# Two-layer trunk: differential attention, gating, convolution, gated feed-forward, RMS norms

A Trainium2 kernel in Tile, and a series of changes to it. Each change is traced through the code, then its result is given.

The kernel keeps the residual rows in `xr` as two chunks of four 128-row tiles, and each block is a Python list of steps that `run` and `interleave` trace in a chosen order. Weights arrive by DMA, many of them in `raw` tiles, and are split into high and low float32r halves in the eight `whl` slots; TensorE multiplies them in three passes into PSUM banks, and VectorE adds the sums into `xtile(t)`. In the second layer a convolution module is followed by a feed-forward block whose down projection runs as seven passes of a Strassen-type scheme over shared accumulator banks. Residual rows are spilled to DRAM in `xd` and normalised rows in `xnd`, and both are read back later. Tile places every semaphore, and the pool tags `whl`, `raw`, `pm`, `pa` and `big` bound how many tiles may be live together.

## The inputs

The reference program's inputs, by name, type and shape:

~~~text
x: float32 [1, 1024, 1024]
norm_mix_g: float32 [2, 1024]
norm_ffn_g: float32 [2, 1024]
ab_w_in: float32 [1, 1024, 2560]
ab_w_out: float32 [1, 1024, 1024]
diff_lq1: float32 [1, 64]
diff_lk1: float32 [1, 64]
diff_lq2: float32 [1, 64]
diff_lk2: float32 [1, 64]
diff_subln_g: float32 [1, 128]
sg_ln_g: float32 [1, 512]
sg_ln_b: float32 [1, 512]
sg_w: float32 [1, 4, 128, 128]
sg_b: float32 [1, 4, 128]
conv_w_in: float32 [1, 1024, 2048]
conv_b_in: float32 [1, 2048]
conv_dw_w: float32 [1, 31, 1024]
conv_dw_b: float32 [1, 1024]
conv_ln_g: float32 [1, 1024]
conv_ln_b: float32 [1, 1024]
conv_w_out: float32 [1, 1024, 1024]
conv_b_out: float32 [1, 1024]
ffn_w_up: float32 [2, 1024, 5632]
ffn_dw_w: float32 [2, 3, 5632]
ffn_dw_b: float32 [2, 5632]
ffn_w_down: float32 [2, 2816, 1024]
final_norm_g: float32 [1024]
~~~

## The kernel

This version passes the check below. Parts that the changes do not touch are left out, as marked.

~~~python
from contextlib import ExitStack
import numpy as np
import concourse.bass as bass
import concourse.tile as tile
from concourse import mybir
from concourse._compat import with_exitstack
from concourse.masks import make_identity
F32 = mybir.dt.float32
F32R = mybir.dt.float32r
I32 = mybir.dt.int32
BF16 = mybir.dt.bfloat16
AF = mybir.ActivationFunctionType
ALU = mybir.AluOpType
AX = mybir.AxisListType
PSUM = bass.MemoryType.PSUM
DRAM = bass.MemoryType.DRAM
P = 128
S = 1024
D = 1024
NT = S // P
DT = D // P
CH = 512
NCH = S // CH
TPC = CH // P
EPS = 1e-6
HID = 2816
HT = HID // P
CW = 31
PAD = CW - 1
NEG = -1e30
LAMBDA_INIT = 0.2
ROOT_K = 1.0 / (16 * 1.000313 ** 2)
ROOT_MAGIC = float(0x1FBB4F2E)
COL_ENGINES = ((("act", "dve"),) * 2, (("act", "pool"),) * 2)
DOWN_ENGINES = (("act", "pool"), ("act", "pool"))
POOL_TAPS = 7
WRAW = 4
WHL = 8
ROWS = 4
AHEAD0, PRE1, AHEAD1 = (6, 7), 4, (4, 4, 3)
HH = HT // 2
AHEAD = 5
SLOT = {1: 0, 7: 1, 2: 2, 4: 3, 5: 4, 6: 5, 3: 6}
DP = HT // 2
DEPTH = 3
S2 = 5
S4 = 3
YB = 12
@with_exitstack
def trunk_kernel(ctx: ExitStack, tc: tile.TileContext, x, norm_mix_g, norm_ffn_g, ab_w_in, ab_w_out,
# ... lines 51 to 57 left out
    const = ctx.enter_context(tc.tile_pool(name="const", bufs=1))
    big = ctx.enter_context(tc.tile_pool(name="big", bufs=2))
    xpool = ctx.enter_context(tc.tile_pool(name="xpool", bufs=2))
    wraw = ctx.enter_context(tc.tile_pool(name="wraw", bufs=WRAW))
    whl = ctx.enter_context(tc.tile_pool(name="whl", bufs=WHL))
    small = ctx.enter_context(tc.tile_pool(name="small", bufs=3))
    wk = ctx.enter_context(tc.tile_pool(name="wk", bufs=1))
    dram = ctx.enter_context(tc.tile_pool(name="dram", bufs=1, space=DRAM))
    psp = {}
    def open_psum(wide):
# ... lines 68 to 70 left out
        for name, n in (("ps2", wide), ("pa", 2), ("pm", 6 - 2 * wide)):
            psp[name] = psp["ctx"].enter_context(tc.tile_pool(name=f"{name}{wide}", bufs=n, space=PSUM))
    open_psum(1)
    ctx.callback(lambda: psp["ctx"].close())
    def bank():
        return psp["pm"].tile([P, 512], F32, tag="pm", name="bank")
    def sbank():
        return psp["pa"].tile([P, 512], F32, tag="pa", name="sbank")
    def bank2():
        return psp["ps2"].tile([P, 1024], F32, tag="ps2", name="bank2")
    def s2(shape, dt=F32):
        return wk.tile(shape, dt, tag="s2", name="s2", bufs=S2)
    def s4(shape, dt=F32):
        return wk.tile(shape, dt, tag="s4", name="s4", bufs=S4)
    def run(steps):
        for f in steps:
            f()
    def interleave(main, shadow, start=0.0, end=1.0):
        n, k = len(main), 0
        for i, f in enumerate(main):
            f()
            frac = ((i + 1) / n - start) / (end - start)
            while k < len(shadow) and frac > 0 and k < frac * len(shadow):
                shadow[k]()
                k += 1
        run(shadow[k:])
    def spread(steps, n):
        return [g for f in steps for g in [f] + [lambda: None] * (n - 1)]
    ident = const.tile([P, P], F32, name="ident")
    make_identity(nc, ident)
    identr = const.tile([P, P], F32R, name="identr")
    nc.vector.tensor_copy(out=identr, in_=ident)
    def rows_to_cols(dst, loads):
        n = sum(c for _, c in loads)
        st = wk.tile([P, P], F32, tag="rtc", name="rtc", bufs=3)
# ... lines 106 to 119 left out
    def stream(load, engines=(("act", "pool"), ("act", "pool"))):
        raw = wraw.tile([P, 1024], F32, tag="raw", name="raw")
        load(raw)
        halves = []
        for h in range(2):
            hl = whl.tile([P, 2, 512], F32R, tag="whl", name="hl")
# ... lines 126 to 128 left out
    PASSES = ((0, 0), (0, 1), (1, 0))
    def load_gain(ap):
        g = wk.tile([P, D], F32, tag="gain", name="gain", bufs=1)
        nc.sync.dma_start(out=g, in_=ap.partition_broadcast(P))
        return g
    def rstd_of(ss, scale, n, tag, out=None):
        v = [small.tile([P, n], F32, tag=f"{tag}v{i}", name="v") for i in range(2)]
        for vi, k in zip(v, (ROOT_K, 0.25)):
            nc.vector.tensor_scalar(out=vi, in0=ss, scalar1=scale * k, scalar2=EPS * k, op0=ALU.mult, op1=ALU.add)
        y = small.tile([P, n], F32, tag=tag + "y", name="y")
        nc.vector.tensor_scalar(out=y.bitcast(I32), in0=v[0].bitcast(I32), scalar1=0.5, scalar2=ROOT_MAGIC,
                                op0=ALU.mult, op1=ALU.add)
        q = small.tile([P, n], F32, tag=tag + "q", name="q")
        for vi in v:
            nc.vector.reciprocal(out=q, in_=y)
            if n <= 2:
                for k in range(n):
                    nc.vector.scalar_tensor_tensor(out=y[:, k:k + 1], in0=q[:, k:k + 1], scalar=vi[:, k:k + 1],
                                                   in1=y[:, k:k + 1], op0=ALU.mult, op1=ALU.add)
            else:
                nc.vector.tensor_mul(out=q, in0=q, in1=vi)
                nc.vector.tensor_add(out=y, in0=y, in1=q)
        out = y if out is None else out
        nc.vector.reciprocal(out=out, in_=y)
        return out
    def rms_tile(xt, gain, junk, out=None):
        ss = small.tile([P, 1], F32, tag="ss", name="ss")
        nc.scalar.activation(out=junk, in_=xt.rearrange("p (j c) -> p j c", c=P), func=AF.Square, accum_out=ss)
        r = rstd_of(ss, 1.0 / D, 1, "n")
        if out is None:
            out = wk.tile([P, D], F32, tag="xn", name="xn", bufs=1)
        nc.vector.scalar_tensor_tensor(out=out, in0=xt, scalar=r, in1=gain, op0=ALU.mult, op1=ALU.mult)
        return out
    def late_norm_steps(c, gain_ap, dst, spill):
        st = {}
        def factor(t):
            if t % TPC == 0:
                st["gain"] = load_gain(gain_ap)
            nc.sync.dma_start(out=spill[0][t * P:(t + 1) * P, :], in_=xtile(t))
            ss = small.tile([P, 1], F32, tag="ss", name="ss")
            junk = wk.tile([P, D], F32, tag="xn", name="xn", bufs=1)
            nc.scalar.activation(out=junk, in_=xtile(t), func=AF.Square, accum_out=ss)
            st[t] = rstd_of(ss, 1.0 / D, 1, "n", small.tile([P, 1], F32, tag="nr", name="nr", bufs=TPC))
        def rest(t):
            if t % TPC == 0:
                dst[c] = new_big()
            xn = wk.tile([P, D], F32, tag="xn", name="xn", bufs=1)
            nc.vector.scalar_tensor_tensor(out=xn, in0=xtile(t), scalar=st[t], in1=st["gain"], op0=ALU.mult, op1=ALU.mult)
            nc.sync.dma_start(out=spill[1][t * P:(t + 1) * P, :], in_=xn)
            transpose_split(xn, dst[c], t, bank)
        return [[lambda t=t, f=f: f(t) for t in range(c * TPC, (c + 1) * TPC)] for f in (factor, rest)]
    def new_big():
        return big.tile([P, 2, DT, CH], F32R, tag="big", name="big")
    def tok(t):
        return slice((t % TPC) * P, (t % TPC + 1) * P)
    def transpose_split(src, dst, t, half_bank=None):
        if half_bank:
            for h in range(2):
# ... lines 187 to 201 left out
        nc.vector.tensor_sub(out=dst[:, 1, :, tok(t)], in0=psv, in1=hi.bitcast(F32))
    def norm_steps(c, src, gain_ap, dst, in_place=False, hb=None, spill=None):
        def f(t):
            xt = src(t)
            if t % TPC == 0:
                dst["gain"] = load_gain(gain_ap)
                dst[c] = new_big()
            junk = dst[c][:, 0, :, tok(t)]
            if spill is not None:
                nc.sync.dma_start(out=spill[0][t * P:(t + 1) * P, :], in_=xt)
            xn = rms_tile(xt, dst["gain"], junk, xt if in_place else None)
            if spill is not None:
                nc.sync.dma_start(out=spill[1][t * P:(t + 1) * P, :], in_=xn)
            transpose_split(xn, dst[c], t, hb)
        return [lambda t=t: f(t) for t in range(c * TPC, (c + 1) * TPC)]
# ... lines 217 to 220 left out
    def col_steps(load, hT, ts, fin, early=False):
        units = []
        def f(t):
            if t is None or not units:
                units_of()
            if t is None:
                return
            late = [delayed.pop(0)] if len(delayed) >= DEPTH else []
            mm(t, late)
        def units_of():
            for dp in range(DT // 2):
                units.extend(stream(lambda raw: load(raw, dp), COL_ENGINES[dp % 2]))
        def mm(t, late):
            ps = bank()
            n = 0
# ... lines 236 to 247 left out
        def f(raw, dp):
            nc.sync.dma_start(out=raw.rearrange("p (two c) -> p two c", two=2),
                              in_=w[dp * 256:(dp + 1) * 256, c0:c0 + 512].rearrange("(two p) c -> p two c", p=P))
        return f
    def two_cols(w, c0, c1):
        def f(raw, dp):
            rv = raw.rearrange("p (two c) -> p two c", two=2)
            for i, c in enumerate((c0, c1)):
                nc.sync.dma_start(out=rv[:, :, i * 256:(i + 1) * 256],
                                  in_=w[dp * 256:(dp + 1) * 256, c:c + 256].rearrange("(two p) c -> p two c", p=P))
        return f
    def chan_unit(w, ct):
# ... lines 260 to 262 left out
        return [h.rearrange("p s (d c) -> p s d c", c=P) for h in hl]
    def chan_mm(hv, hT, ps=None):
        ps = bank() if ps is None else ps
        n = 0
# ... lines 267 to 271 left out
    xr = {}
    def xtile(t):
        return xr[t // TPC][:, t % TPC, :]
    og = dram.tile([S, D], F32, name="og")
    vd = dram.tile([S, 512], F32, name="vd")
    kd = dram.tile([P, 8, S], F32, name="kd")
    qd = dram.tile([P, 8, 2, S], F32, name="qd")
    xd = [dram.tile([S, D], F32, name=f"xd{l}") for l in range(2)]
    phd = dram.tile([P, HT, 2, S], F32, name="phd")
    pcd = dram.tile([P, HT, 2, CH], F32, name="pcd")
    phs = dram.tile([P, 7, HH, CH], F32, name="phs")
    xnd = dram.tile([S, D], F32, name="xnd")
    M = ExitStack()
    mp = M.enter_context(tc.tile_pool(name="mix", bufs=1))
    hT0 = {}
    def x_load(t):
        xt = mp.tile([P, D], F32, tag="e", name="xt", bufs=3)
# ... lines 289 to 303 left out
    def qk_fin(hp):
        def f(ps, t):
            psv = ps.rearrange("p (a m c) -> p a m c", a=2, c=64)
            tab = mp.tile([P, 2, 2, 64], F32, tag="tab", name="tab", bufs=1)
# ... lines 308 to 318 left out
            rk = mp.tile([P, 4, 2, 64], F32R, tag="held", name="held", bufs=DEPTH + 1)
# ... lines 320 to 322 left out
            def second():
# ... lines 324 to 333 left out
                kst = mp.tile([P, 4, P], F32, tag="sec", name="sec", bufs=1)
# ... lines 335 to 342 left out
    def att_steps(c, h):
        st = {}
        nk = (c + 1) * CH
        def load():
            flush()
            qk = xpool.tile([P, 4096], F32R, tag="x16", name="qk")
            st["k"] = qk[:, 0:2048].rearrange("p (m t) -> p m t", m=2)
            st["q"] = qk[:, 2048:4096].rearrange("p (m b t) -> p m b t", m=2, b=2)
            nc.sync.dma_start(out=st["k"][:, :, :nk].bitcast(F32), in_=kd[:, 2 * h:2 * h + 2, :nk])
            nc.sync.dma_start(out=st["q"].bitcast(F32), in_=qd[:, 2 * h:2 * h + 2, :, c * CH:(c + 1) * CH])
            st["v"] = []
            for u in range(c + 1):
                vh = mp.tile([P, TPC, P], F32, tag="vh", name="vh", bufs=2)
                nc.sync.dma_start(out=vh, in_=vd[u * CH:(u + 1) * CH, h * P:(h + 1) * P].rearrange("(t p) e -> p t e", p=P))
                st["v"].append(vh)
            st["o"] = mp.tile([P, TPC, P], F32, tag="o4", name="o4", bufs=1)
            st["ss"] = small.tile([P, TPC], F32, tag="ss4", name="ss4")
        def unit(i):
# ... lines 361 to 364 left out
            L = (i + 1) * P
# ... lines 366 to 368 left out
            sm = small.tile([P, 2], F32, tag="sm", name="sm")
            nm = small.tile([P, 2], F32, tag="nm", name="nm")
            sc = None
            for m in range(2):
# ... lines 373 to 387 left out
                if nh == 2 or m == 1:
                    for mm in ((m,) if nh == 2 else (0, 1)):
                        if nh == 2 or mm == 0:
                            et = mp.tile([P, S], F32, tag="e", name="e", bufs=3)
# ... lines 392 to 396 left out
            rs = small.tile([P, 2], F32, tag="rs", name="rs")
            nc.vector.reciprocal(out=rs, in_=sm)
            cf = small.tile([P, 1], F32, tag="cf", name="cf")
# ... lines 400 to 403 left out
            aT = mp.tile([P, S], F32, tag="aT", name="aT", bufs=1)
# ... lines 405 to 425 left out
    def gate_fin(j):
        st = {}
        def f(ps, t):
            if t == 0:
                lngb = mp.tile([P, 2, 256], F32, tag="lngb", name="lngb", bufs=1)
                nc.sync.dma_start(out=lngb[:, 0, :], in_=sg_ln_g[0, j * 256:(j + 1) * 256].partition_broadcast(P))
                nc.sync.dma_start(out=lngb[:, 1, :], in_=sg_ln_b[0, j * 256:(j + 1) * 256].partition_broadcast(P))
                st["gb"] = lngb
            lngb = st["gb"]
            mv = small.tile([P, 2, 2], F32, tag="mv4", name="mv4", bufs=2)
            uz = mp.tile([P, 512], F32, tag="held", name="held", bufs=DEPTH + 1)
            nc.scalar.activation(out=uz, in_=ps, func=AF.Gelu_apprx_tanh)
            zn = uz[:, 256:512]
            for g in range(2):
                bs = small.tile([P, 6], F32, tag="bst", name="bst")
                nc.vector.bn_stats(out=bs, in_=zn[:, g * P:(g + 1) * P])
                nc.vector.bn_aggr(out=mv[:, g, :], in_=bs)
            r = rstd_of(mv[:, :, 1], 1.0, 2, "z")
            for g in range(2):
                zg = zn[:, g * P:(g + 1) * P]
                nc.vector.tensor_scalar(out=zg, in0=zg, scalar1=mv[:, g, 0:1], scalar2=r[:, g:g + 1],
                                        op0=ALU.subtract, op1=ALU.mult)
            nc.vector.tensor_mul(out=zn, in0=zn, in1=lngb[:, 0, :])
            nc.vector.tensor_add(out=zn, in0=zn, in1=lngb[:, 1, :])
            def second():
                pz = bank()
                for g in range(2):
                    nc.tensor.matmul(pz[:, g * P:(g + 1) * P], lhsT=sgwT[:, j * 2 + g, :], rhs=zn[:, g * P:(g + 1) * P],
                                     start=True, stop=True)
                gt = mp.tile([P, 256], F32, tag="sec", name="sec", bufs=1)
                for g in range(2):
                    nc.vector.scalar_tensor_tensor(out=gt[:, g * P:(g + 1) * P], in0=pz[:, g * P:(g + 1) * P],
                                                   scalar=sgbT[:, j * 2 + g:j * 2 + g + 1], in1=uz[:, g * P:(g + 1) * P],
                                                   op0=ALU.add, op1=ALU.mult)
                nc.sync.dma_start(out=og[t * P:(t + 1) * P, 512 + j * 256:512 + (j + 1) * 256], in_=gt)
            return second
# ... lines 462 to 467 left out
    def og_steps(c):
        def f(t):
            if t % TPC == 0:
                ogT[c] = new_big()
            ot = mp.tile([P, D], F32, tag="e", name="ot", bufs=3)
            nc.sync.dma_start(out=ot, in_=og[t * P:(t + 1) * P, :])
            transpose_split(ot, ogT[c], t)
        return [lambda t=t: f(t) for t in range(c * TPC, (c + 1) * TPC)]
    def out_steps(w, actT, c, prepare, after=None):
        def fin(half):
            def f(ps, t):
                if half == 0 and t % TPC == 0:
                    prepare(c)
                xt = xtile(t)[:, half * 512:(half + 1) * 512]
                nc.vector.tensor_add(out=xt, in0=ps, in1=xt)
                if after:
                    after(xt, half)
            return f
        return [f for half in range(2) for f in col_steps(plain_cols(w, half * 512), actT, range(c * TPC, (c + 1) * TPC), fin(half))]
    dws = []
    def sums(jj, a11, a21, a12, a22):
        sx = wk.tile([P, 2, CH], F32, tag="xn", name="sx", bufs=1)
# ... lines 490 to 504 left out
    def settle():
        while pending:
            pending.pop(0)()
    def part(raw, lo_eng):
        hl = whl.tile([P, 2, 512], F32R, tag="whl", name="hl")
# ... lines 510 to 518 left out
    def ahead_steps(l, hT, js):
        def f(j):
            g = wraw.tile([P, 1024], F32, tag="raw", name="raw")
            nc.sync.dma_start(out=g.rearrange("p (d c) -> p d c", c=P),
                              in_=ffn_w_up[l][:, (HT + j) * P:(HT + j + 1) * P].rearrange("(d p) c -> p d c", p=P))
            pc = s4([P, 2, CH])
            a1, a2 = part(g[:, :512], "pool"), part(g[:, 512:], "pool")
            A, B = bank(), bank()
            product(A, a1, lambda sa, d: hT[0][:, sa, d, :], True, True)
            nc.scalar.copy(out=pc[:, 0, :], in_=A)
            product(B, a2, lambda sa, d: hT[0][:, sa, 4 + d, :], True, True)
            nc.vector.tensor_add(out=pc[:, 1, :], in0=B, in1=pc[:, 0, :])
            nc.sync.dma_start(out=pcd[:, j, :, :], in_=pc)
        return [lambda j=j: f(j) for j in js]
    def head_steps(l, c, hT, js):
        dw, halo, w_up = dws[l], halo1, ffn_w_up[l]
        def up(ct):
            ps = chan_mm(chan_unit(w_up, ct), hT[c])
            y = s2([P, CH])
            nc.scalar.activation(out=y, in_=ps, func=AF.Identity, scale=dw[:, 2, ct:ct + 1], bias=dw[:, 3, ct:ct + 1])
            for k in range(2):
                sh = 2 - k
                nc.vector.scalar_tensor_tensor(out=y[:, sh:], in0=ps[:, :CH - sh], scalar=dw[:, k, ct:ct + 1],
                                               in1=y[:, sh:], op0=ALU.mult, op1=ALU.add)
                if c > 0:
                    nc.vector.scalar_tensor_tensor(out=y[:, :sh], in0=halo[:, ct, k:2], scalar=dw[:, k, ct:ct + 1],
                                                   in1=y[:, :sh], op0=ALU.mult, op1=ALU.add)
            if c < NCH - 1:
                nc.vector.tensor_copy(out=halo[:, ct, :], in_=ps[:, CH - 2:])
            return y
        cur = {}
        def up_g(j):
            cur["g"] = yg = up(HT + j)
            nc.scalar.activation(out=yg, in_=yg, func=AF.Silu)
        def up_a(j):
            ya = up(j)
            nc.vector.tensor_tensor(out=ya, in0=ya, in1=cur["g"], op=ALU.mult)
            if c == 0:
                nc.sync.dma_start(out=phs[:, SLOT[1 + j // HH], j % HH, :], in_=ya)
            elif j < HH:
                cur["v"] = ya
            else:
                jj = j - HH
                old = s4([P, S])
                nc.sync.dma_start(out=old.rearrange("p (i c) -> p i c", i=2), in_=phs[:, 0:3:2, jj, :])
                sums(jj, old[:, :CH], cur["v"], old[:, CH:], ya)
                run(stores)
                stores.clear()
                nc.sync.dma_start(out=phs[:, SLOT[4], jj, :], in_=ya)
                nc.sync.dma_start(out=phs[:, SLOT[7], jj, :], in_=cur["v"])
        return [f for j in js for f in (lambda j=j: up_g(j), lambda j=j: up_a(j))]
    def combos(l, hT, up_pool):
        T = {}
        def f(k):
            if k == 0:
                T["row"] = []
                T[1], T[2] = (xpool.tile([P, 2, 4, CH], F32R, tag="x16", name="t12") for _ in range(2))
                T[3] = up_pool.tile([P, 2, 4, CH], F32R, name="t3")
            xs = []
            for c in range(2):
                t = c * TPC + k
                xt = s4([P, D]) if c else up_pool.tile([P, D], F32, tag="row", name="xa", bufs=ROWS)
                nc.sync.dma_start(out=xt, in_=xnd[t * P:(t + 1) * P, :])
                xs.append(xt)
            xa, xb = xs
            nc.vector.tensor_sub(out=xa[:, :512], in0=xb[:, :512], in1=xa[:, :512])
            nc.vector.tensor_sub(out=xb[:, :512], in0=xb[:, 512:], in1=xb[:, :512])
            nc.vector.tensor_sub(out=xb[:, 512:], in0=xb[:, 512:], in1=xa[:, :512])
            nc.vector.tensor_sub(out=xa[:, 512:], in0=xa[:, 512:], in1=xb[:, 512:])
            for i, src in ((1, xa[:, :512]), (3, xb[:, :512]), (2, xb[:, 512:])):
                turn(src, T[i][:, 0, :, tok(k)], T[i][:, 1, :, tok(k)])
            T["row"].append(xa)
        def turn(src, hi, lo):
            T["n"] = T.get("n", 0) + 1
            ps = (sbank, bank)[T["n"] % 2]()
            for d in range(4):
                nc.tensor.transpose(ps[:, d * P:(d + 1) * P], src[:, d * P:(d + 1) * P], ident)
            psv = ps.rearrange("p (j c) -> p j c", c=P)
            nc.scalar.copy(out=hi, in_=psv)
            nc.vector.tensor_sub(out=lo, in0=psv, in1=hi.bitcast(F32))
# ... lines 599 to 601 left out
    def pair_steps(l, hT, T, js, ahead, up_pool):
        dw, w_up = dws[l], ffn_w_up[l]
        B = {1: lambda sa, d: hT[0][:, sa, d, :], 2: lambda sa, d: hT[0][:, sa, 4 + d, :],
# ... lines 605 to 607 left out
        def row():
            r = up_pool.tile([P, S + 2], F32, tag="row", name="row", bufs=ROWS)
            nc.gpsimd.memset(r[:, :2], 0.0)
            return r
        def conv(r, ct):
            y = bank2()
            nc.scalar.activation(out=y, in_=r[:, 2:], func=AF.Identity, scale=dw[:, 2, ct:ct + 1], bias=dw[:, 3, ct:ct + 1])
            for k in (1, 0):
                nc.vector.scalar_tensor_tensor(out=y, in0=r[:, k:k + S], scalar=dw[:, k, ct:ct + 1], in1=y,
                                               op0=ALU.mult, op1=ALU.add)
            return y
        def f(j):
            g, v = (wraw.tile([P, 1024], F32, tag="raw", name="raw") for _ in range(2))
# ... lines 621 to 625 left out
            rg, rv_, p1 = row(), row(), up_pool.tile([P, CH], F32, tag="p1", name="p1", bufs=2)
            if early:
                nc.sync.dma_start(out=p1, in_=pcd[:, j, 0, :])
                nc.sync.dma_start(out=rg[:, 2:2 + CH], in_=pcd[:, j, 1, :])
            run(stores)
            stores.clear()
            s = s2([P, 512])
            if not early:
                a1 = part(g1, "pool")
# ... lines 635 to 638 left out
            a6 = part(s, "dve")
            nc.gpsimd.tensor_sub(out=s, in0=g2, in1=s)
            a3 = part(s, "pool")
            a7 = part(v1, "pool")
# ... lines 643 to 645 left out
            A, C = bank(), bank()
            p5, u2 = s2([P, CH]), s2([P, CH])
            if not early:
                product(A, a1, B[1], True, False)
# ... lines 650 to 669 left out
            yg = up_pool.tile([P, S], F32, tag="yg", name="yg", bufs=1)
# ... lines 671 to 689 left out
        pair = {}
        return [lambda j=j: f(j) for j in js]
    def down_pair_steps(l, dpool):
        w_dn = ffn_w_down[l]
        W, banks = {}, {}
        ADDS = {5: [(1, 1)], 3: [(0, 1)], 2: [(0, 0)], 1: [(0, 0)], 6: [(0, 1)], 7: [(1, 1)], 4: [(1, 0)]}
        ORDER, QUARTER = (2, 1, 5, 3, 6, 7, 4), {2: (1, 0), 1: (0, 0), 5: (0, 1), 3: (1, 1)}
        def place(jj):
            if jj < 2:
                W[jj] = [wraw.tile([P, 1024], F32, tag="raw", name="w0") for _ in range(2)]
            elif jj == HH - 1:
                W[jj] = [dpool.tile([P, 1024], F32, name=f"wl{i}") for i in range(2)]
            else:
                if (jj - 2) % 4 == 0:
                    W["big"] = big.tile([P, 8, 1024], F32, tag="big", name="wb")
                i = 2 * ((jj - 2) % 4)
                W[jj] = [W["big"][:, i, :], W["big"][:, i + 1, :]]
        def load(n, jj):
            k, h = QUARTER[n]
            dst, r = W[jj][k][:, h * 512:(h + 1) * 512], (k * HH + jj) * P
            pin(nc.sync.dma_start(out=dst, in_=w_dn[r:r + P, h * 512:(h + 1) * 512]))
        def weight(n, jj):
# ... lines 712 to 715 left out
            if n == 5:
                t1 = s2([P, 512])
                nc.vector.tensor_sub(out=t1, in0=b12, in1=b11)
                return t1
# ... lines 720 to 726 left out
        def unit(raw, lo_eng):
            hl = whl.tile([P, 2, 512], F32R, tag="whl", name="hl")
            split_hi_lo(raw, hl[:, 0, :], hl[:, 1, :], lo_eng=lo_eng)
            return hl
        def f(n, js):
            if js[0] == 0 and n == 1:
                banks["a"] = [bank() for _ in range(TPC)]
            if js[0] == 0 and n in (2, 5):
                two = bank2()
                banks["c"] = [sbank(), sbank(), two[:, :512], two[:, 512:]]
            ps, end = banks["c" if n in (2, 5, 3) else "a"], js[-1] == HH - 1
            if n == 2 and js[0] < 5:
                if js[0] == 0:
                    banks["early"] = xpool.tile([P, 8, 512], F32, tag="x16", name="early")
                raw = banks["early"][:, js[0]:js[0] + 2, :]
            else:
                raw = dpool.tile([P, 2, 512], F32, tag="ph", name="ph", bufs=4)
            nc.sync.dma_start(out=raw[:, :len(js), :], in_=phs[:, SLOT[n], js[0]:js[-1] + 1, :])
            us = []
            for i, jj in enumerate(js):
                us.append((unit(weight(n, jj), "dve"), unit(raw[:, i, :], "dve")))
                p = ORDER.index(n) * HH + jj + AHEAD
                if p // HH in (1, 2, 3):
                    load(ORDER[p // HH], p % HH)
            for grp in [us] if end else [[u] for u in us]:
                for k in range(TPC):
                    i, m = 0, 3 * len(grp)
                    for w, a in grp:
                        for sa, sw in PASSES:
                            nc.tensor.matmul(ps[k], lhsT=a[:, sa, k * P:(k + 1) * P], rhs=w[:, sw, :],
                                             start=(n in (5, 2, 1) and js[0] == 0 and i == 0),
                                             stop=(end and n in (3, 2, 4) and i == m - 1), skip_group_check=True)
                            i += 1
                    if end:
                        for r, h in ADDS[n]:
                            xt = xtile(r_tile(n, k))[:, h * 512:(h + 1) * 512]
                            nc.vector.tensor_add(out=xt, in0=ps[k], in1=xt)
        def r_tile(n, k):
            return ADDS[n][0][0] * TPC + k
        groups = [[0]] + [[i, i + 1] for i in range(1, HH, 2)]
        return [lambda n=n, js=js: f(n, js) for n in ORDER for js in groups]
    def down_steps(l, c):
        w_dn = ffn_w_down[l]
        st = {}
        def f(half, dp):
            if dp == 0:
                st["ps"] = [bank() for _ in range(TPC)]
            wd = stream(lambda raw: plain_cols(w_dn, half * 512)(raw, dp), DOWN_ENGINES)
            ph = [whl.tile([P, 2, 512], F32R, tag="whl", name="ph") for _ in range(2)]
            for i in range(2):
                nc.sync.dma_start(out=ph[i].bitcast(F32), in_=phd[:, 2 * dp + i, :, c * CH:(c + 1) * CH])
            if dp == DP - 2:
                st["held"] = (wd, ph)
                return
            held = [(wd, ph)]
            if dp == DP - 1:
                held.insert(0, st["held"])
            for k in range(TPC):
                n, ps = 0, st["ps"][k]
                for wds, phs in held:
                    for i in range(2):
                        for sa, sw in PASSES:
                            nc.tensor.matmul(ps, lhsT=phs[i][:, sa, k * P:(k + 1) * P], rhs=wds[i][:, sw, :],
                                             start=(dp == 0 and n == 0), stop=(dp == DP - 1 and n == 11))
                            n += 1
                if dp == DP - 1:
                    xt = xtile(c * TPC + k)[:, half * 512:(half + 1) * 512]
                    nc.vector.tensor_add(out=xt, in0=ps, in1=xt)
        return [lambda half=half, dp=dp: f(half, dp) for half in range(2) for dp in range(DP)]
    def x_from(src):
        def f(c):
            xr[c] = xpool.tile([P, TPC, D], F32, tag="x16", name="xr")
            nc.sync.dma_start(out=xr[c], in_=src[c * CH:(c + 1) * CH, :].rearrange("(t p) d -> p t d", p=P))
        return f
    def order(l):
        return list(range(HT)) if l == 0 else [j for k in range(HH) for j in (k, HH + k)]
    maskb = mp.tile([P, P], BF16, name="maskb")
    identb = mp.tile([P, P], BF16, name="identb")
    nc.vector.tensor_copy(out=identb, in_=ident)
    mf = wk.tile([P, P], F32, tag="rtc", name="rtc", bufs=3)
    nc.gpsimd.memset(mf, 0.0)
    nc.gpsimd.affine_select(out=mf, in_=mf, compare_op=ALU.is_ge, fill=NEG, base=0,
                            pattern=[[-1, P]], channel_multiplier=1)
    nc.vector.tensor_copy(out=maskb, in_=mf)
# ... lines 811 to 816 left out
    ls = mp.tile([P, 2], F32, name="ls")
    nc.vector.reduce_sum(out=ls, in_=lp, axis=AX.X)
    nc.scalar.activation(out=ls, in_=ls, func=AF.Exp)
    nlam = mp.tile([P, 1], F32, name="nlam")
    nc.vector.tensor_sub(out=nlam, in0=ls[:, 1:2], in1=ls[:, 0:1])
    nc.vector.tensor_scalar_add(out=nlam, in0=nlam, scalar1=-LAMBDA_INIT)
    g08 = mp.tile([P, P], F32, name="g08")
    nc.sync.dma_start(out=g08, in_=diff_subln_g[0].partition_broadcast(P))
    nc.vector.tensor_scalar_mul(out=g08, in0=g08, scalar1=1.0 - LAMBDA_INIT)
    sgwT = mp.tile([P, 4, P], F32, name="sgwT")
    sgbT = mp.tile([P, 4], F32, name="sgbT")
    rows_to_cols(sgbT, [(sg_b[0], 4)])
    for g in range(4):
        st = wk.tile([P, P], F32, tag="rtc", name="rtc", bufs=3)
# ... lines 831 to 836 left out
    cw = const.tile([P, DT, CW], F32, name="cw")
    cb = const.tile([P, 40], F32, name="cb")
    yhalo = const.tile([P, DT, PAD], F32, name="yhalo")
    nc.gpsimd.memset(yhalo, 0.0)
    halo1 = yhalo.rearrange("p c d -> p (c d)")[:, :4 * HT].rearrange("p (c k) -> p c k", k=2)
    for l in range(2):
        dws.append(const.tile([P, 4, 2 * HT], F32, name=f"dw{l}"))
    def const_steps():
        rv = lambda ap: ap.rearrange("(c p) -> c p", p=P)
        def taps(c):
            st = wk.tile([CW, P], F32, tag="rtc", name="rtc", bufs=3)
# ... lines 848 to 870 left out
    def ffn_rest(l, hT, js, ahead, head, late):
        with tc.tile_pool(name=f"up{l}", bufs=1) as up_pool:
# ... lines 873 to 878 left out
            run(pair_steps(l, hT, T, js, ahead, up_pool))
    def ahead_of(l, hT, js, counts):
        js = (js[::2] + js[1::2])[:sum(counts)]
        steps = ahead_steps(l, hT, js)
        return set(js), [steps[sum(counts[:i]):sum(counts[:i + 1])] for i in range(len(counts))]
# ... lines 884 to 889 left out
    C = ExitStack()
    cp = C.enter_context(tc.tile_pool(name="conv", bufs=1))
    def conv_in_steps(c, hT, ys, wide=False):
        def f(ct):
            wa = chan_unit(conv_w_in[0], ct)
            wg = chan_unit(conv_w_in[0], DT + ct)
            y = cp.tile([P, PAD + CH], F32, tag="yb", name="yb", bufs=YB)
            nc.scalar.copy(out=y[:, :PAD], in_=yhalo[:, ct, :])
            two = bank2() if wide else None
            pa = chan_mm(wa, hT[c], two[:, :512] if wide else None)
            pg = chan_mm(wg, hT[c], two[:, 512:] if wide else None)
            sg = s2([P, CH])
            nc.scalar.activation(out=sg, in_=pg, func=AF.Sigmoid, bias=cb[:, 8 + ct:9 + ct])
            nc.vector.scalar_tensor_tensor(out=y[:, PAD:], in0=pa, scalar=cb[:, ct:ct + 1], in1=sg,
                                           op0=ALU.add, op1=ALU.mult)
            if c < NCH - 1:
                nc.scalar.copy(out=yhalo[:, ct, :], in_=y[:, CH:])
            ys.append(y)
        return [lambda ct=ct: f(ct) for ct in range(DT)]
    def dw_steps(ys):
        st = {}
        def begin(ct):
            y = ys[ct]
            st["acc"] = acc = sbank()
            nc.scalar.activation(out=acc, in_=y[:, PAD:], func=AF.Identity, scale=cw[:, ct, PAD:PAD + 1],
                                 bias=cb[:, 16 + ct:17 + ct])
            st["ap"] = ap = cp.tile([P, CH], F32, tag="ap", name="ap", bufs=1)
            nc.scalar.activation(out=ap, in_=y[:, 0:CH], func=AF.Copy, scale=cw[:, ct, 0:1])
        def pool_tap(ct, k):
            pr = cp.tile([P, CH], F32, tag="pr", name="pr", bufs=2)
            nc.scalar.activation(out=pr, in_=ys[ct][:, k:k + CH], func=AF.Copy, scale=cw[:, ct, k:k + 1])
            nc.gpsimd.tensor_add(out=st["ap"], in0=st["ap"], in1=pr)
        def dve_tap(ct, k):
            nc.vector.scalar_tensor_tensor(out=st["acc"], in0=ys[ct][:, k:k + CH], scalar=cw[:, ct, k:k + 1],
                                           in1=st["acc"], op0=ALU.mult, op1=ALU.add)
        def end(ct):
            nc.vector.tensor_tensor(out=ys[ct][:, PAD:], in0=st["acc"], in1=st["ap"], op=ALU.add)
        steps = []
        for ct in range(DT):
            steps.append(lambda ct=ct: begin(ct))
            ptaps = list(range(1, 1 + POOL_TAPS))
            dtaps = list(range(1 + POOL_TAPS, PAD))
            while dtaps or ptaps:
                if ptaps:
                    steps.append(lambda ct=ct, k=ptaps.pop(0): pool_tap(ct, k))
                for _ in range(4):
                    if dtaps:
                        steps.append(lambda ct=ct, k=dtaps.pop(0): dve_tap(ct, k))
            steps.append(lambda ct=ct: end(ct))
        return steps
    def ln_steps(c, ys, acT):
        def f(t):
            if t % TPC == 0:
                acT[c] = new_big()
            ps = bank2()
            bs = small.tile([P, 2, 6], F32, tag="cst2", name="cst2")
            for ct in range(DT):
                nc.tensor.transpose(ps[:, ct * P:(ct + 1) * P], ys[ct][:, PAD + (t % TPC) * P:PAD + (t % TPC + 1) * P], ident)
            for half in range(2):
                nc.vector.bn_stats(out=bs[:, half, :], in_=ps[:, half * 512:(half + 1) * 512])
            mv = small.tile([P, 2], F32, tag="mv", name="mv")
            nc.vector.bn_aggr(out=mv, in_=bs)
            r = rstd_of(mv[:, 1:2], 1.0, 1, "c")
            nb = small.tile([P, 1], F32, tag="nb", name="nb")
            nc.vector.scalar_tensor_tensor(out=nb, in0=mv[:, 0:1], scalar=-1.0, in1=r, op0=ALU.mult, op1=ALU.mult)
            yn = cp.tile([P, D], F32, tag="yn", name="yn", bufs=1)
            nc.scalar.activation(out=yn, in_=ps, func=AF.Identity, scale=r, bias=nb)
            for half in range(2):
                pt = sbank()
                sl = cp.tile([P, 512], F32, tag="sl", name="sl", bufs=1)
                for k in range(4):
                    ct = half * 4 + k
                    nc.tensor.transpose(pt[:, k * P:(k + 1) * P], yn[:, ct * P:(ct + 1) * P], ident)
                for k in range(4):
                    ct = half * 4 + k
                    nc.scalar.activation(out=sl[:, k * P:(k + 1) * P], in_=pt[:, k * P:(k + 1) * P], func=AF.Silu,
                                         scale=cb[:, 24 + ct:25 + ct], bias=cb[:, 32 + ct:33 + ct])
                hs = slice(half * 4, half * 4 + 4)
                split_hi_lo(sl.rearrange("p (c k) -> p c k", k=P), acT[c][:, 0, hs, tok(t)], acT[c][:, 1, hs, tok(t)],
                            lo_eng="dve")
        return [lambda t=t: f(t) for t in range(c * TPC, (c + 1) * TPC)]
    def out_bias(c):
        st = {}
        def f(xt, half):
            if half not in st:
                st[half] = s2([P, 512])
                nc.sync.dma_start(out=st[half], in_=conv_b_out[0, half * 512:(half + 1) * 512].partition_broadcast(P))
            nc.gpsimd.tensor_add(out=xt, in0=xt, in1=st[half])
        return f
    hC, hF1, acT = {}, {}, {}
    ys = [[], []]
    for c in range(NCH):
        x_from(xd[0])(c)
    run(down_steps(0, 0))
    d1 = down_steps(0, 1)
    interleave(d1[:4], norm_steps(0, xtile, norm_mix_g[1], hC, hb=sbank), 0.0, 1.0)
    d1, ci = d1[4:], conv_in_steps(0, hC, ys[0], True)
    run([ci[0], d1[0], ci[1], d1[1]])
    interleave([f for pair in zip(ci[2:], d1[2:8]) for f in pair] + d1[8:], dw_steps(ys[0]), 0.0, 1.0)
    ci = conv_in_steps(1, hC, ys[1])
    run([f for pair in zip(norm_steps(1, xtile, norm_mix_g[1], hC, hb=sbank), ln_steps(0, ys[0], acT)) for f in pair])
    run(ci[:4])
    dws1 = dw_steps(ys[1])
    interleave(out_steps(conv_w_out[0], acT, 0, lambda c: None, out_bias(0)) + ci[4:], dws1[:len(dws1) // 2], 0.0, 1.0)
    js = order(1)
    a1, (ahead1, mid1, late1) = ahead_of(1, hF1, js[PRE1:], AHEAD1)
    interleave(norm_steps(0, xtile, norm_ffn_g[1], hF1, spill=(xd[1], xnd)) +
               head_steps(1, 0, hF1, js[:PRE1]) + ahead1,
               dws1[len(dws1) // 2:] + spread(ln_steps(1, ys[1], acT), 16), 0.0, 0.9)
    nf = late_norm_steps(1, norm_ffn_g[1], hF1, (xd[1], xnd))
    o1 = out_steps(conv_w_out[0], acT, 1, lambda c: None, out_bias(1))
    run(o1[:TPC + 1] + [f for p in zip(o1[TPC + 1:], nf[0]) for f in p] + [mid1[0], nf[0][3]])
    interleave(mid1[1:], nf[1], 0.0, 0.9)
    C.close()
    ffn_rest(1, hF1, js[PRE1:], a1, head_steps(1, 1, hF1, js[:PRE1]), late1)
    def final_steps(c):
        st = {}
        def f(t):
            if t % TPC == 0:
                st["g"] = load_gain(final_norm_g)
            xt = xtile(t)
            junk = wk.tile([P, D], F32, tag="xn", name="xn", bufs=1)
            ss = small.tile([P, 2], F32, tag="sm", name="ss2")
            for h in range(2):
                hs = slice(h * 512, (h + 1) * 512)
                nc.scalar.activation(out=junk[:, hs], in_=xt[:, hs], func=AF.Square, accum_out=ss[:, h:h + 1])
            nc.vector.tensor_add(out=ss[:, 0:1], in0=ss[:, 0:1], in1=ss[:, 1:2])
            halves = [slice(h * 512, (h + 1) * 512) for h in range(2)]
            g = st["g"]
            late = c * TPC + TPC - t
            for h, hs in enumerate(halves):
                if late > 1 or h == 1:
                    eng = nc.vector if late == 1 or (late == 2 and h == 1) else nc.gpsimd
                    eng.tensor_mul(out=xt[:, hs], in0=xt[:, hs], in1=g[:, hs])
            r = rstd_of(ss[:, 0:1], 1.0 / D, 1, "n")
            for h, hs in enumerate(halves):
                if late > 1 or h == 1:
                    nc.scalar.activation(out=xt[:, hs], in_=xt[:, hs], func=AF.Copy, scale=r)
                else:
                    nc.vector.scalar_tensor_tensor(out=xt[:, hs], in0=xt[:, hs], scalar=r, in1=g[:, hs],
                                                   op0=ALU.mult, op1=ALU.mult)
                nc.sync.dma_start(out=out_v[t * P:(t + 1) * P, hs], in_=xt[:, hs])
        return [lambda t=t: f(t) for t in range(c * TPC, (c + 1) * TPC)]
    with tc.tile_pool(name="down", bufs=1) as dpool:
        ds = down_pair_steps(1, dpool)
        k = 5 * len(ds) // 7
        run(ds[:2])
        settle()
        run(stores)
        run(ds[2:4])
        x_from(xd[1])(0)
        run(ds[4:9])
        x_from(xd[1])(1)
        run(ds[9:k])
        interleave(ds[k:], final_steps(0), 0.0, 0.8)
        run(final_steps(1))
_INS = ["x", "norm_mix_g", "norm_ffn_g", "ab_w_in", "ab_w_out", "diff_lq1", "diff_lk1", "diff_lq2", "diff_lk2",
        "diff_subln_g", "sg_ln_g", "sg_ln_b", "sg_w", "sg_b", "conv_w_in", "conv_b_in", "conv_dw_w", "conv_dw_b",
        "conv_ln_g", "conv_ln_b", "conv_w_out", "conv_b_out", "ffn_w_up", "ffn_dw_w", "ffn_dw_b", "ffn_w_down",
        "final_norm_g"]
def rope_tables():
    f = np.float32
    inv = (f(1.0) / (f(10000.0) ** (np.arange(0, 64, 2, dtype=f) / f(64)))).astype(f)
    ang = (np.arange(S, dtype=f)[:, None] * inv[None, :]).astype(f)
    c, s = np.cos(ang).astype(f), np.sin(ang).astype(f)
    cs = np.stack([np.concatenate([c, c], -1), np.concatenate([-s, s], -1)], 1)
    return np.ascontiguousarray(np.stack([cs * f(0.125), cs], 2)).astype(f)
def kernel(**inputs):
# ... lines 1058 to 1061 left out
    for name in _INS:
        a = np.ascontiguousarray(inputs[name])
        arrays[f"in_{name}"] = a
        args.append(nc.dram_tensor(f"in_{name}", a.shape, mybir.dt.from_np(a.dtype), kind="ExternalInput").ap())
    tab = rope_tables()
    arrays["rope_tab"] = tab
    args.append(nc.dram_tensor("rope_tab", tab.shape, F32, kind="ExternalInput").ap())
    args.append(nc.dram_tensor("out_0", (1, S, D), F32, kind="ExternalOutput").ap())
    with tile.TileContext(nc, schedule_with_timeline_sim=True) as tc:
        trunk_kernel(tc, *args)
    r = run_bass_kernel_spmd(nc, [arrays], core_ids=[0])
    return r.results[0]["out_0"]
~~~

## The check

Each version is built for the chip and then run in the instruction-level simulator with its race detector on. The run must end, and the outputs must be finite and agree with the reference within bounds. A version can fail by a data race (a PSUM bank conflict among them), a semaphore race, a deadlock, NaN or inf, wrong values, a read of memory that it has not written, or a refusal by the build. The simulator fills memory that was never written with NaN and refuses most reads of bytes that still belong to an earlier tile. Tile gives a tile its slot at its first write; tiles of one tag take their slots in the order in which the code first writes them, while other ready work may be reordered; a deadlock over slots is found when the kernel is built.

## Change 1, to the kernel above

~~~diff
--- before.py
+++ after.py
@@ -748,6 +748,11 @@
                 p = ORDER.index(n) * HH + jj + AHEAD
                 if p // HH in (1, 2, 3):
                     load(ORDER[p // HH], p % HH)
+            if n == ORDER[-1] and js[-1] == HH - 3:
+                banks["held"] = us
+                return
+            if n == ORDER[-1] and end:
+                us = banks["held"] + us
             for grp in [us] if end else [[u] for u in us]:
                 for k in range(TPC):
                     i, m = 0, 3 * len(grp)
@@ -987,15 +992,29 @@
     run([ci[0], d1[0], ci[1], d1[1]])
     interleave([f for pair in zip(ci[2:], d1[2:8]) for f in pair] + d1[8:], dw_steps(ys[0]), 0.0, 1.0)
     ci = conv_in_steps(1, hC, ys[1])
-    run([f for pair in zip(norm_steps(1, xtile, norm_mix_g[1], hC, hb=sbank), ln_steps(0, ys[0], acT)) for f in pair])
-    run(ci[:4])
+    def soon(steps):
+        with tc.high_priority():
+            run(steps)
+    nm, l0 = norm_steps(1, xtile, norm_mix_g[1], hC, hb=sbank), ln_steps(0, ys[0], acT)
+    co = out_steps(conv_w_out[0], acT, 0, lambda c: None, out_bias(0))
+    nf = late_norm_steps(0, norm_ffn_g[1], hF1, (xd[1], xnd))
+    soon([nm[0], l0[0], nm[1], l0[1]])
+    run(co[:1])
+    soon([nm[2], l0[2]])
+    run(co[1:2])
+    soon([nm[3], l0[3]])
+    run(co[2:4])
     dws1 = dw_steps(ys[1])
-    interleave(out_steps(conv_w_out[0], acT, 0, lambda c: None, out_bias(0)) + ci[4:], dws1[:len(dws1) // 2], 0.0, 1.0)
+    half = len(dws1) // 2
+    f = [lambda k=k: soon([nf[0][k]]) for k in range(TPC)]
+    r = [lambda k=k: soon([nf[1][k]]) for k in range(TPC)]
+    interleave([ci[0], co[2], ci[1], co[3], ci[2], co[4], f[0], ci[3], co[5], f[1], co[6], f[2], co[7], f[3]],
+               dws1[:half // 2], 0.2, 1.0)
+    interleave([f for p in zip(ci[4:], r) for f in p], dws1[half // 2:half], 0.0, 1.0)
     js = order(1)
     a1, (ahead1, mid1, late1) = ahead_of(1, hF1, js[PRE1:], AHEAD1)
-    interleave(norm_steps(0, xtile, norm_ffn_g[1], hF1, spill=(xd[1], xnd)) +
-               head_steps(1, 0, hF1, js[:PRE1]) + ahead1,
-               dws1[len(dws1) // 2:] + spread(ln_steps(1, ys[1], acT), 16), 0.0, 0.9)
+    interleave(head_steps(1, 0, hF1, js[:PRE1]) + ahead1,
+               dws1[half:] + spread(ln_steps(1, ys[1], acT), 16), 0.0, 0.9)
     nf = late_norm_steps(1, norm_ffn_g[1], hF1, (xd[1], xnd))
     o1 = out_steps(conv_w_out[0], acT, 1, lambda c: None, out_bias(1))
     run(o1[:TPC + 1] + [f for p in zip(o1[TPC + 1:], nf[0]) for f in p] + [mid1[0], nf[0][3]])
@@ -1004,35 +1023,31 @@
     ffn_rest(1, hF1, js[PRE1:], a1, head_steps(1, 1, hF1, js[:PRE1]), late1)
     def final_steps(c):
         st = {}
-        def f(t):
+        left, right = slice(0, 512), slice(512, 1024)
+        def square(t, hs):
+            junk = wk.tile([P, 512], F32, tag="s2", name="junk", bufs=S2)
+            ss = small.tile([P, 1], F32, tag="nr", name="fs", bufs=TPC) if hs.start else small.tile([P, 1], F32, tag="ss", name="ss")
+            nc.scalar.activation(out=junk, in_=xtile(t)[:, hs], func=AF.Square, accum_out=ss)
+            return ss
+        def first(t):
             if t % TPC == 0:
                 st["g"] = load_gain(final_norm_g)
+            st[t] = square(t, right)
+            nc.gpsimd.tensor_mul(out=xtile(t)[:, right], in0=xtile(t)[:, right], in1=st["g"][:, right])
+        def second(t):
             xt = xtile(t)
-            junk = wk.tile([P, D], F32, tag="xn", name="xn", bufs=1)
-            ss = small.tile([P, 2], F32, tag="sm", name="ss2")
-            for h in range(2):
-                hs = slice(h * 512, (h + 1) * 512)
-                nc.scalar.activation(out=junk[:, hs], in_=xt[:, hs], func=AF.Square, accum_out=ss[:, h:h + 1])
-            nc.vector.tensor_add(out=ss[:, 0:1], in0=ss[:, 0:1], in1=ss[:, 1:2])
-            halves = [slice(h * 512, (h + 1) * 512) for h in range(2)]
-            g = st["g"]
-            late = c * TPC + TPC - t
-            for h, hs in enumerate(halves):
-                if late > 1 or h == 1:
-                    eng = nc.vector if late == 1 or (late == 2 and h == 1) else nc.gpsimd
-                    eng.tensor_mul(out=xt[:, hs], in0=xt[:, hs], in1=g[:, hs])
-            r = rstd_of(ss[:, 0:1], 1.0 / D, 1, "n")
-            for h, hs in enumerate(halves):
-                if late > 1 or h == 1:
-                    nc.scalar.activation(out=xt[:, hs], in_=xt[:, hs], func=AF.Copy, scale=r)
-                else:
-                    nc.vector.scalar_tensor_tensor(out=xt[:, hs], in0=xt[:, hs], scalar=r, in1=g[:, hs],
-                                                   op0=ALU.mult, op1=ALU.mult)
+            ss = square(t, left)
+            nc.vector.tensor_add(out=ss, in0=ss, in1=st[t])
+            r = rstd_of(ss, 1.0 / D, 1, "n")
+            nc.vector.scalar_tensor_tensor(out=xt[:, left], in0=xt[:, left], scalar=r, in1=st["g"][:, left],
+                                           op0=ALU.mult, op1=ALU.mult)
+            nc.scalar.activation(out=xt[:, right], in_=xt[:, right], func=AF.Copy, scale=r)
+            for hs in (left, right):
                 nc.sync.dma_start(out=out_v[t * P:(t + 1) * P, hs], in_=xt[:, hs])
-        return [lambda t=t: f(t) for t in range(c * TPC, (c + 1) * TPC)]
+        return [[lambda t=t, f=f: f(t) for t in range(c * TPC, (c + 1) * TPC)] for f in (first, second)]
     with tc.tile_pool(name="down", bufs=1) as dpool:
         ds = down_pair_steps(1, dpool)
-        k = 5 * len(ds) // 7
+        n = len(ds) // 7
         run(ds[:2])
         settle()
         run(stores)
@@ -1040,9 +1055,13 @@
         x_from(xd[1])(0)
         run(ds[4:9])
         x_from(xd[1])(1)
-        run(ds[9:k])
-        interleave(ds[k:], final_steps(0), 0.0, 0.8)
-        run(final_steps(1))
+        run(ds[9:5 * n])
+        f0, f1 = final_steps(0), final_steps(1)
+        interleave(ds[5 * n:6 * n], [f for p in zip(*f0) for f in p], 0.0, 0.8)
+        with tc.high_priority():
+            run(f1[0])
+        run(ds[6 * n:])
+        run(f1[1])
 _INS = ["x", "norm_mix_g", "norm_ffn_g", "ab_w_in", "ab_w_out", "diff_lq1", "diff_lk1", "diff_lq2", "diff_lk2",
         "diff_subln_g", "sg_ln_g", "sg_ln_b", "sg_w", "sg_b", "conv_w_in", "conv_b_in", "conv_dw_w", "conv_dw_b",
         "conv_ln_g", "conv_ln_b", "conv_w_out", "conv_b_out", "ffn_w_up", "ffn_dw_w", "ffn_dw_b", "ffn_w_down",
~~~

The change reorders the second layer's norm and convolution steps, some under `tc.high_priority()`, holds one operand group in the last down pass, and splits `final_steps` into right-half and left-half stages. Two things are to be checked: whether each step of `co` runs exactly once and reads its `whl` units before `ci` reuses their slots, and whether `first` reads only right halves of `xtile(t)` that are already complete.

`TPC` is 4, so `co[0]` to `co[3]` are the left-half steps. `run(co[:1])`, `run(co[1:2])` and `run(co[2:4])` execute them; the `interleave` list then names `co[2]` and `co[3]` again. `units_of` filled all `WHL` = 8 slots, and `units` is not empty, so the repeated steps read the same eight tiles.

`ci[0]` precedes the repeated `co[2]`, and its first `hl` waits for one of those slots. They are released only after the repeated matmuls, which write `ps = bank()`. Tag `pm` keeps code order, so that tile comes after `pa` and `pg` of `ci[0]`, also `bank()` tiles because `wide` is False, and their matmuls need the waiting `hl`. The circle is closed; `ci[0]` and `ci[1]` keep the four `raw` slots, so `ci[2]` waits as well. A second fault, sums added twice into `xtile(2)` and `xtile(3)`, is never reached, because slots are resolved when the kernel is built.

`first` is in order: pass 7 adds `(1, 1)` before `f1[0]`, and pass 4 adds only `(1, 0)`.

Verdict: it deadlocks.

Result: the version deadlocked.

~~~text
DeadlockException: Deadlock detected!
Tile raw_12122 (needed by I-12123, InstDMACopy from kernel.py::260) is waiting for a slot of tag 'raw' (without tag= or offset=, a tile's tag is its name) of pool 'wraw' (bufs=4); all of that tag's slots are held by raw_11912, raw_11920, raw_12010, raw_12018.
Tile hl_11914 (needed by I-11915, InstTensorCopy from kernel.py::115) is waiting for a slot of tag 'whl' of pool 'whl' (bufs=8); all of that tag's slots are held by hl_11604, hl_11607, hl_11612, hl_11615, hl_11620, hl_11623, hl_11628, hl_11631.
Tile gain_14114 (needed by I-14115, InstDMACopy from kernel.py::132) is waiting for a slot of tag 'gain' (without tag= or offset=, a tile's tag is its name) of pool 'wk' (bufs=1); all of that tag's slots are held by gain_12269.
[cut]
~~~

## Change 2, to the kernel above

~~~diff
--- before.py
+++ after.py
@@ -589,8 +589,7 @@
                 turn(src, T[i][:, 0, :, tok(k)], T[i][:, 1, :, tok(k)])
             T["row"].append(xa)
         def turn(src, hi, lo):
-            T["n"] = T.get("n", 0) + 1
-            ps = (sbank, bank)[T["n"] % 2]()
+            ps = sbank()
             for d in range(4):
                 nc.tensor.transpose(ps[:, d * P:(d + 1) * P], src[:, d * P:(d + 1) * P], ident)
             psv = ps.rearrange("p (j c) -> p j c", c=P)
~~~

The change makes `turn` in `combos` take every PSUM tile from `sbank()` where it had alternated between `sbank()` and `bank()`. Two things are to be checked: whether both readers of `ps`, the copy to `hi` and the subtraction to `lo`, free a `pa` slot for the next `turn` without a cyclic wait, and whether no other `sbank()` user keeps `pa` slots across `combos`.

`turn` writes `ps` with four 128-column transposes; `nc.scalar.copy(out=hi, in_=psv)` and `nc.vector.tensor_sub(out=lo, in0=psv, in1=hi.bitcast(F32))` then read it. `open_psum` lists `("pa", 2)` for either `wide`. `combos` makes 4 × 3 + 4 = 16 calls, the four being those of `last`, so each call from the third on takes a slot released by an earlier call. `T[1]`, `T[2]` and `T[3]` are allocated once, at `k == 0`, so neither reader asks for another `pa` slot, and the subtraction reads `ps` and the `hi` that the copy wrote. Every wait for a `pa` slot points from a later call to an earlier one, which leaves no cycle.

Of the other users before the last `ffn_rest`, `dw_steps` holds `acc` longest, from `begin` to `end`, and `ln_steps` reads `pt` within its own step. The `run` and `interleave` calls execute these lists, and the `norm_steps` lists with `hb=sbank`, whole, with `run(shadow[k:])` for the remainder, before `C.close()` and the last `ffn_rest`. `head_steps` and `ahead_steps`, which are passed into `ffn_rest`, take `bank()` tiles. `banks["c"]` takes both `pa` slots, but `down_pair_steps` is called after `ffn_rest` returns, so its first writes come behind those of `combos`.

Verdict: it passes the check.

Result: the version passed the check.

## Change 3, to the kernel above

~~~diff
--- before.py
+++ after.py
@@ -748,6 +748,11 @@
                 p = ORDER.index(n) * HH + jj + AHEAD
                 if p // HH in (1, 2, 3):
                     load(ORDER[p // HH], p % HH)
+            if n == ORDER[-1] and js[-1] == HH - 3:
+                banks["held"] = us
+                return
+            if n == ORDER[-1] and end:
+                us = banks["held"] + us
             for grp in [us] if end else [[u] for u in us]:
                 for k in range(TPC):
                     i, m = 0, 3 * len(grp)
@@ -987,15 +992,29 @@
     run([ci[0], d1[0], ci[1], d1[1]])
     interleave([f for pair in zip(ci[2:], d1[2:8]) for f in pair] + d1[8:], dw_steps(ys[0]), 0.0, 1.0)
     ci = conv_in_steps(1, hC, ys[1])
-    run([f for pair in zip(norm_steps(1, xtile, norm_mix_g[1], hC, hb=sbank), ln_steps(0, ys[0], acT)) for f in pair])
-    run(ci[:4])
+    def soon(steps):
+        with tc.high_priority():
+            run(steps)
+    nm, l0 = norm_steps(1, xtile, norm_mix_g[1], hC, hb=sbank), ln_steps(0, ys[0], acT)
+    co = out_steps(conv_w_out[0], acT, 0, lambda c: None, out_bias(0))
+    nf = late_norm_steps(0, norm_ffn_g[1], hF1, (xd[1], xnd))
+    soon([nm[0], l0[0], nm[1], l0[1]])
+    run(co[:1])
+    soon([nm[2], l0[2]])
+    run(co[1:2])
+    soon([nm[3], l0[3]])
+    run(co[2:4])
     dws1 = dw_steps(ys[1])
-    interleave(out_steps(conv_w_out[0], acT, 0, lambda c: None, out_bias(0)) + ci[4:], dws1[:len(dws1) // 2], 0.0, 1.0)
+    half = len(dws1) // 2
+    f = [lambda k=k: soon([nf[0][k]]) for k in range(TPC)]
+    r = [lambda k=k: soon([nf[1][k]]) for k in range(TPC)]
+    interleave(ci[:4] + [co[4], f[0], co[5], f[1], co[6], f[2], co[7], f[3]],
+               dws1[:half // 2], 0.2, 1.0)
+    interleave([f for p in zip(ci[4:], r) for f in p], dws1[half // 2:half], 0.0, 1.0)
     js = order(1)
     a1, (ahead1, mid1, late1) = ahead_of(1, hF1, js[PRE1:], AHEAD1)
-    interleave(norm_steps(0, xtile, norm_ffn_g[1], hF1, spill=(xd[1], xnd)) +
-               head_steps(1, 0, hF1, js[:PRE1]) + ahead1,
-               dws1[len(dws1) // 2:] + spread(ln_steps(1, ys[1], acT), 16), 0.0, 0.9)
+    interleave(head_steps(1, 0, hF1, js[:PRE1]) + ahead1,
+               dws1[half:] + spread(ln_steps(1, ys[1], acT), 16), 0.0, 0.9)
     nf = late_norm_steps(1, norm_ffn_g[1], hF1, (xd[1], xnd))
     o1 = out_steps(conv_w_out[0], acT, 1, lambda c: None, out_bias(1))
     run(o1[:TPC + 1] + [f for p in zip(o1[TPC + 1:], nf[0]) for f in p] + [mid1[0], nf[0][3]])
@@ -1004,35 +1023,31 @@
     ffn_rest(1, hF1, js[PRE1:], a1, head_steps(1, 1, hF1, js[:PRE1]), late1)
     def final_steps(c):
         st = {}
-        def f(t):
+        left, right = slice(0, 512), slice(512, 1024)
+        def square(t, hs):
+            junk = wk.tile([P, 512], F32, tag="s2", name="junk", bufs=S2)
+            ss = small.tile([P, 1], F32, tag="nr", name="fs", bufs=TPC) if hs.start else small.tile([P, 1], F32, tag="ss", name="ss")
+            nc.scalar.activation(out=junk, in_=xtile(t)[:, hs], func=AF.Square, accum_out=ss)
+            return ss
+        def first(t):
             if t % TPC == 0:
                 st["g"] = load_gain(final_norm_g)
+            st[t] = square(t, right)
+            nc.gpsimd.tensor_mul(out=xtile(t)[:, right], in0=xtile(t)[:, right], in1=st["g"][:, right])
+        def second(t):
             xt = xtile(t)
-            junk = wk.tile([P, D], F32, tag="xn", name="xn", bufs=1)
-            ss = small.tile([P, 2], F32, tag="sm", name="ss2")
-            for h in range(2):
-                hs = slice(h * 512, (h + 1) * 512)
-                nc.scalar.activation(out=junk[:, hs], in_=xt[:, hs], func=AF.Square, accum_out=ss[:, h:h + 1])
-            nc.vector.tensor_add(out=ss[:, 0:1], in0=ss[:, 0:1], in1=ss[:, 1:2])
-            halves = [slice(h * 512, (h + 1) * 512) for h in range(2)]
-            g = st["g"]
-            late = c * TPC + TPC - t
-            for h, hs in enumerate(halves):
-                if late > 1 or h == 1:
-                    eng = nc.vector if late == 1 or (late == 2 and h == 1) else nc.gpsimd
-                    eng.tensor_mul(out=xt[:, hs], in0=xt[:, hs], in1=g[:, hs])
-            r = rstd_of(ss[:, 0:1], 1.0 / D, 1, "n")
-            for h, hs in enumerate(halves):
-                if late > 1 or h == 1:
-                    nc.scalar.activation(out=xt[:, hs], in_=xt[:, hs], func=AF.Copy, scale=r)
-                else:
-                    nc.vector.scalar_tensor_tensor(out=xt[:, hs], in0=xt[:, hs], scalar=r, in1=g[:, hs],
-                                                   op0=ALU.mult, op1=ALU.mult)
+            ss = square(t, left)
+            nc.vector.tensor_add(out=ss, in0=ss, in1=st[t])
+            r = rstd_of(ss, 1.0 / D, 1, "n")
+            nc.vector.scalar_tensor_tensor(out=xt[:, left], in0=xt[:, left], scalar=r, in1=st["g"][:, left],
+                                           op0=ALU.mult, op1=ALU.mult)
+            nc.scalar.activation(out=xt[:, right], in_=xt[:, right], func=AF.Copy, scale=r)
+            for hs in (left, right):
                 nc.sync.dma_start(out=out_v[t * P:(t + 1) * P, hs], in_=xt[:, hs])
-        return [lambda t=t: f(t) for t in range(c * TPC, (c + 1) * TPC)]
+        return [[lambda t=t, f=f: f(t) for t in range(c * TPC, (c + 1) * TPC)] for f in (first, second)]
     with tc.tile_pool(name="down", bufs=1) as dpool:
         ds = down_pair_steps(1, dpool)
-        k = 5 * len(ds) // 7
+        n = len(ds) // 7
         run(ds[:2])
         settle()
         run(stores)
@@ -1040,9 +1055,13 @@
         x_from(xd[1])(0)
         run(ds[4:9])
         x_from(xd[1])(1)
-        run(ds[9:k])
-        interleave(ds[k:], final_steps(0), 0.0, 0.8)
-        run(final_steps(1))
+        run(ds[9:5 * n])
+        f0, f1 = final_steps(0), final_steps(1)
+        interleave(ds[5 * n:6 * n], [f for p in zip(*f0) for f in p], 0.0, 0.8)
+        with tc.high_priority():
+            run(f1[0])
+        run(ds[6 * n:])
+        run(f1[1])
 _INS = ["x", "norm_mix_g", "norm_ffn_g", "ab_w_in", "ab_w_out", "diff_lq1", "diff_lk1", "diff_lq2", "diff_lk2",
         "diff_subln_g", "sg_ln_g", "sg_ln_b", "sg_w", "sg_b", "conv_w_in", "conv_b_in", "conv_dw_w", "conv_dw_b",
         "conv_ln_g", "conv_ln_b", "conv_w_out", "conv_b_out", "ffn_w_up", "ffn_dw_w", "ffn_dw_b", "ffn_w_down",
~~~

The change reorders the second layer's norm and convolution steps, some under `tc.high_priority()`, merges the last two operand groups of the final down pass, and splits `final_steps` into two stages. Two things are to be checked: whether the `whl` slots can hold `banks["held"]` together with the last group's operands, and whether each `co` step runs once, its `whl` units read before `ci` needs their slots.

`HH` is 11, so `groups` is `[0]`, `[1, 2]` up to `[9, 10]`. In pass 4, group `[7, 8]` meets `js[-1] == HH - 3`: its two pairs are four `whl` tiles, kept in `banks["held"]`. Group `[9, 10]` makes four more, and 4 + 4 equals `WHL` = 8. Group `[5, 6]` was read by matmuls in its own step, so its slots come free without help from the held ones. The joined `grp` gives `m` = 12, and `stop` falls on the twelfth matmul of each `k`.

`run(co[:1])`, `run(co[1:2])` and `run(co[2:4])` execute `co[0]` to `co[3]`, and the `interleave` list names `co[4]` to `co[7]`, each once. `co[0]` fills all eight `whl` slots; `co[3]` is their last reader and precedes `ci[0]`. `ci[:4]` is traced whole before `co[4]` asks for eight again, and `ci[4:]` comes after `co[7]`. The `bank()` tiles follow the same code order, so none of these `whl` waits points forward. Of the two `big` slots, the one with `acT[0]` has `co[7]` as last reader, before `r[0]` asks for `hF1[0]`. `f[k]` stands behind `co[4 + k]`, so both halves of `xtile(k)` are summed before the spill. In `final_steps`, `f1[0]` reads the right halves of the second chunk after pass 7 has added `(1, 1)`, and pass 4 adds only `(1, 0)`, which `f1[1]` reads afterwards.

Verdict: it passes the check.

Result: the version passed the check.

## Change 4, on top of change 3

~~~diff
--- before.py
+++ after.py
@@ -748,11 +748,6 @@
                 p = ORDER.index(n) * HH + jj + AHEAD
                 if p // HH in (1, 2, 3):
                     load(ORDER[p // HH], p % HH)
-            if n == ORDER[-1] and js[-1] == HH - 3:
-                banks["held"] = us
-                return
-            if n == ORDER[-1] and end:
-                us = banks["held"] + us
             for grp in [us] if end else [[u] for u in us]:
                 for k in range(TPC):
                     i, m = 0, 3 * len(grp)
~~~

The change removes `banks["held"]`, so the next-to-last group of the final down pass issues its matmuls in its own step. Two things are to be checked: whether every operand pair of that pass is accumulated exactly once into `banks["a"]`, and whether `stop`, with `m` taken from `len(grp)`, falls on the last matmul into each `ps[k]` before the add into `xtile`.

`groups` covers indices 0 to 10 once: `[0]`, then five pairs up to `[9, 10]`. In pass 4, `ps` is `banks["a"]`, since 4 is not in `(2, 5, 3)`. The first five steps issue `[[u] for u in us]`, nine operand pairs of three matmuls per `k`, and the end step issues `[us]`, two pairs and six matmuls: 27 + 6 = 33 = 11 × 3. `us` is local to one step, so the operands of `[7, 8]` are issued there and nowhere else. `start` needs `n in (5, 2, 1)`, so pass 4 accumulates onto passes 1, 6 and 7.

In the end step `len(grp)` is 2, so `m` is 6. `i` restarts at 0 for every `k`, and `i == m - 1` is the sixth and last matmul into that `ps[k]`. Earlier steps have `end` False and set no `stop`. There is a single `grp` at the end, so `ADDS[4]` is applied once per `k`, after these matmuls, and Tile orders the VectorE read behind the writes it depends on. The sums reaching `xtile` are complete.

Verdict: it passes the check.

Result: the version passed the check.

## Change 5, on top of change 3

~~~diff
--- before.py
+++ after.py
@@ -589,8 +589,7 @@
                 turn(src, T[i][:, 0, :, tok(k)], T[i][:, 1, :, tok(k)])
             T["row"].append(xa)
         def turn(src, hi, lo):
-            T["n"] = T.get("n", 0) + 1
-            ps = (sbank, bank)[T["n"] % 2]()
+            ps = sbank()
             for d in range(4):
                 nc.tensor.transpose(ps[:, d * P:(d + 1) * P], src[:, d * P:(d + 1) * P], ident)
             psv = ps.rearrange("p (j c) -> p j c", c=P)
~~~

The change drops the counter `T["n"]` and has `turn` in `combos` transpose into `sbank()` tiles only. Two things are to be checked: whether the two `pa` slots can serve successive `turn` calls in first-write order, among the other `sbank()` users of the reordered schedule, without deadlock, and whether each `ps` is read into both `hi` and `lo` before its slot is rewritten.

The `sbank()` tiles of the reordered schedule are first written in code order: those of `nm` and `l0` inside `soon`, one `acc` per channel tile of `dws1`, then two `pt` per step of `ln_steps(1, ys[1], acT)`. `end` reads each `acc`, and each `pt` is read in its own step. The `soon` and `interleave` calls execute these lists whole before `C.close()`. The later `nf[1]` steps pass `bank` to `transpose_split`, and `head_steps` and `ahead_steps` use `bank()` too. `combos`, inside `ffn_rest`, then writes its 16 tiles through the two slots; `banks["c"]` is requested only after `ffn_rest` has returned. No earlier tile waits for a later one.

Within one `turn`, four transposes fill `ps`, ScalarE copies it to `hi`, and VectorE subtracts `hi` from it into `lo`. Both are recorded accessors of `ps`, so its release depends on both, and the call that next takes its slot cannot write it before that. Their destinations are slices of `T[i]`, allocated at `k == 0`, or, for `last`, of `hT[1]`, so neither reader needs a `pa` slot to finish.

Verdict: it passes the check.

Result: the version passed the check.
